# A change to a kernel

A Trainium2 kernel in Tile. Each change is traced through the code before it is run; then its result is given, and at the end why.

## The inputs

From the reference program:

~~~python
D_MODEL = 1024
BATCH = 1
SEQ = 512
DEPTH = 2
GRID_W = 64
CTX_LEN = 256
N_MIXERS = 3
Q_BLOCK = 128
ROPE_THETA = 10000.0
NORM_EPS = 1e-6
N_MOD = 6
MLA_HEADS = 8
MLA_Q_LORA = 512
MLA_KV_LORA = 256
MLA_NOPE = 128
MLA_ROPE = 64
MLA_V = 128
CONV_WIDTH = 3
CONV_DIM = D_MODEL
GQA_HEADS = 16
GQA_KV_HEADS = 8
GQA_HEAD_DIM = 128
MOE_GROUPS = 4
MOE_EXPERTS_PER_GROUP = 8
MOE_EXPERTS = MOE_GROUPS * MOE_EXPERTS_PER_GROUP
MOE_TOP_K = 2
MOE_FF = 512
MOE_BLOCK = 128
kernel_name = "hybrid_mla_conv_gqa_hier_moe_dit"
~~~

The reference program's inputs, by name, type and shape:

~~~text
x: float32 [1, 512, 1024]
c: float32 [1, 1024]
ctx: float32 [1, 256, 1024]
c_ctx: float32 [1024]
w_mod: float32 [2, 1024, 6144]
b_mod: float32 [2, 6144]
norm_mix_g: float32 [2, 1024]
norm_ffn_g: float32 [2, 1024]
mla_w_dq: float32 [1, 1024, 512]
mla_g_q: float32 [1, 512]
mla_w_uq: float32 [1, 512, 1536]
mla_w_dkv: float32 [1, 1024, 320]
mla_g_kv: float32 [1, 256]
mla_w_ukv: float32 [1, 256, 2048]
mla_w_o: float32 [1, 1024, 1024]
conv_w_in: float32 [1, 1024, 3072]
conv_w: float32 [1, 3, 1024]
conv_w_out: float32 [1, 1024, 1024]
gqa_w_qkv: float32 [0, 1024, 4096]
gqa_q_norm_g: float32 [0, 128]
gqa_k_norm_g: float32 [0, 128]
gqa_w_o: float32 [0, 2048, 1024]
moe_w_group: float32 [2, 1024, 4]
moe_b_group: float32 [2, 4]
moe_w_expert: float32 [2, 1024, 32]
moe_b_expert: float32 [2, 32]
moe_w_gate: float32 [2, 32, 1024, 512]
moe_w_up: float32 [2, 32, 1024, 512]
moe_w_down: float32 [2, 32, 512, 1024]
final_norm_g: float32 [1024]
~~~

## The kernel

This version passes the check below. Parts that the changes do not touch are left out, as marked.

~~~python
from contextlib import ExitStack
import numpy as np
import concourse.bass as bass
import concourse.tile as tile
from concourse import mybir
from concourse._compat import with_exitstack
F32 = mybir.dt.float32
F32R = mybir.dt.float32r
BF16 = mybir.dt.bfloat16
I32 = mybir.dt.int32
AF = mybir.ActivationFunctionType
ALU = mybir.AluOpType
AX = mybir.AxisListType.X
PSUM = bass.MemoryType.PSUM
P = 128
D = 1024
SEQ = 512
# ... lines 18 to 26 left out
EXPERTS = 32
GROUPS = 4
PER = 8
FF = 512
SLOTS = 64
# ... lines 32 to 34 left out
NTAB = 5
C_ID = 0
C_IOTA = C_ID + P
# ... lines 38 to 49 left out
def _constants():
# ... lines 51 to 62 left out
    for t in range(4):
        for a in range(2):
            at = t * 32 + a * half
            k[:, C_COST + at:C_COST + at + half] = cos[a, t * P:(t + 1) * P]
            k[:, C_SINT + at:C_SINT + at + half] = sin[a, t * P:(t + 1) * P]
# ... lines 68 to 74 left out
def backbone(ctx: ExitStack, tc: tile.TileContext, A, out):
    nc = tc.nc
    sync, act, dve, pool, pe = nc.sync, nc.scalar, nc.vector, nc.gpsimd, nc.tensor
    keep = ctx.enter_context(tc.tile_pool(name="keep", bufs=1))
# ... lines 79 to 87 left out
    def split(hi, lo, src, lo_engine=dve):
        act.copy(hi, src)
        lo_engine.tensor_sub(lo, src, hi.bitcast(F32))
# ... lines 91 to 103 left out
    for r in range(2):
        act.activation(cond[:, :, r], craw[:, r, :], AF.Silu)
# ... lines 106 to 124 left out
    ident = kc[:, C_ID:C_ID + P]
    iota = kc[:, C_IOTA:C_IOTA + SEQ]
# ... lines 127 to 133 left out
    R = keep.tile([P, 4, EXPERTS, NTAB], BF16, name="R")
    posm = keep.tile([P, 4, EXPERTS], F32, name="posm")
    novi = keep.tile([1, EXPERTS], I32, name="novi")
    wayi = keep.tile([1, EXPERTS], I32, name="wayi")
# ... lines 138 to 141 left out
    def mod_product(mps, mv, j, first, last):
        for i in range(4):
            pe.matmul(mps[32 * i:32 * i + 32, :], cond[:, j, :], mv[:, i // 2, i % 2],
                      start=first, stop=last, tile_position=(0, 32 * i))
    def mod_finish(psum, macc, l, g):
        nr = 2 if (l, g) == (0, 0) else 1
        tps = psum.tile([P, 4, P], F32, tag="s1", name=f"mtp{l}{g}")
        for q in range(4):
            pe.transpose(tps[:, q, :], macc[:, :, q], ident)
# ... lines 151 to 163 left out
    def mod_steps(psum, wacc, l, v, h, blk, by_pool):
# ... lines 165 to 169 left out
        def step(j):
            w, c = mv[j // 4][:, j % 4], lat[:, j:j + 1]
            if j == 0:
                act.activation(wacc, w, AF.Identity, scale=c)
            elif by_pool:
                if j % 2:
                    dve.tensor_scalar_mul(w, w, c)
                else:
                    act.activation(w, w, AF.Identity, scale=c)
# ... lines 179 to 181 left out
        def finish():
            ps = psum.tile([P, 8], F32, tag="s1", name=f"mps{l}{v}{h}")
            wv = wacc.rearrange("k (p j) -> k p j", j=8)
            hs = slice(64 * h, 64 * h + 64)
            for j in range(8):
                pe.matmul(ps[hs, j:j + 1], wv[:, :, j], ones[:, :1], start=True, stop=True, tile_position=(0, 64 * h))
# ... lines 188 to 191 left out
    def diag_rows(diag, col, engine=dve):
        engine.tensor_mul(diag.rearrange("k (p j) -> k p j", j=8),
                       ident.unsqueeze(2).to_broadcast([P, P, 8]),
# ... lines 195 to 208 left out
    def sq_sum(dst, src, width, junk):
        act.activation(junk[:, :width], src, AF.Square, accum_out=dst)
    def norms(srcs, junk):
# ... lines 212 to 217 left out
        def step(i):
            at = 10 * (i // 2) + i % 2
            sq_sum(nrm[:, at:at + 1], srcs[i], D, junk(i))
# ... lines 221 to 223 left out
    def keep_clock(psum, tag, n, name, after=None):
        ps = psum.tile([P, 512], F32, tag=tag, name=f"idle{name}")
        if after is not None:
            pe.matmul(ps[:, :P], ones, after, start=True, stop=True)
        for i in range(n):
            pe.matmul(ps, tri_b, tri_b.unsqueeze(1).to_broadcast([P, 4, P]), start=True, stop=True)
    def transposed(tp, src):
        v = src.rearrange("t (p j) -> t j p", j=8)
        for j in range(8):
            pe.transpose(tp[j // 4][:, j % 4, :], v[:, j, :], ident)
    STEPS = SEQ // SLOTS + 1
    gates = {(l, e, i): None for l in range(DEPTH) for e in range(EXPERTS) for i in range(4)}
    downs = {}
    def load_gates(l, n, big):
        e, h, w = n // 4, n % 4 // 2, ("moe_w_gate", "moe_w_up")[n % 2]
        if e < EXPERTS:
            b = (ozblk if n % 11 in (2, 3) else big)(f"gu{l}_{n}", F32).rearrange("p (j f) -> p j f", j=4)
            sync.dma_start(b, A[w][l, e].rearrange("(p j) f -> p j f", j=8)[:, 4 * h:4 * h + 4, :])
            gates[l, e, n % 4] = b
    def load_down(l, e):
        if e < EXPERTS:
            downs[l, e] = []
            for h in range(2):
                b = wblk(f"d{l}_{e}_{h}").rearrange("p (q f) -> p q f", q=2)
                sync.dma_start(b, A["moe_w_down"][l, e][256 * h:256 * h + 256].rearrange("(q p) f -> p q f", q=2))
                downs[l, e].append(b)
    def wo_half(w, nm, dh, rawblk, blk):
# ... lines 251 to 258 left out
        def make(kh, k):
# ... lines 260 to 262 left out
            s = slice(k * 512, (k + 1) * 512)
# ... lines 264 to 268 left out
    def out_projection(psum, sp, l, hi, lo, halves, x, big, within, per_tile, begun):
# ... lines 270 to 273 left out
        for dh in range(2):
            wh, wl = halves[dh]
            for t in range(4):
                ps, done = begun.get(n) or (psum.tile([P, 512], F32, tag="s1", name=f"op{l}{dh}{t}"), [])
                for k in range(len(done), 8):
                    s = slice(k % 4 * 512, (k % 4 + 1) * 512)
# ... lines 280 to 282 left out
                if n == len(begun) // 2:
                    for h in range(2):
                        gps = psum.tile([P, 512], F32, tag="s1", name=f"g1ps{l}{h}")
                        pe.matmul(gps, ones, diag[:, h * 512:(h + 1) * 512], start=True, stop=True)
                        act.copy(g1[:, h * 512:(h + 1) * 512], gps)
                    diag_rows(diag, mcol[:, l, 5, 0, :], pool)
                if n == 3:
                    gps = psum.tile([P, 512], F32, tag="s1", name=f"g2ps{l}")
                    for h in range(2):
                        pe.matmul(gps[64 * h:64 * h + 64, :], ones[:, :64], diag[:, h * 512:(h + 1) * 512],
                                  start=True, stop=True, tile_position=(0, 64 * h))
                    act.copy(diag[:, :512], gps)
# ... lines 295 to 304 left out
    def router_parts(psum, sp, l, x, big):
        NL = GROUPS + EXPERTS
# ... lines 307 to 318 left out
        tb = big(f"rtmp{l}")
        dve.memset(tb[:, :1], 0.0)
        fparts = [big(f"fp{l}{i}", BF16).rearrange("p (w f) -> p w f", w=4) for i in range(3)]
        def part(t, w):
            return (fparts[t][:, w] if t < 3 else fparts[w][:, 3]).rearrange("k (j p) -> k j p", j=8)
        def weights():
# ... lines 325 to 328 left out
            act.copy(dg[:NL, 0:1], ps[:NL, 0:1])
            dve.tensor_scalar_mul(dg[:NL], ident[:NL, :NL], dg[:NL, 0:1])
# ... lines 331 to 333 left out
        def shifts():
# ... lines 335 to 337 left out
            act.copy(shr, ps)
        def square(t):
            if t == 0:
                hold["xn"] = big(f"xn{l}").rearrange("p (b f) -> p b f", b=2)
                hold["fT"] = tb[:, D:].rearrange("p (j t) -> p j t", j=8)
# ... lines 343 to 347 left out
        def parts_of(t, w):
            v = hold["xn"][:, t % 2].rearrange("k (p j) -> k j p", j=8)
            act.copy(part(t, w), v)
            if w < 2:
                (dve if w and t < 2 else pool).tensor_sub(v, v, part(t, w))
# ... lines 353 to 355 left out
        def turned(t):
            tp, fT = hold[t], hold["fT"]
            act.copy(fT[:, :4], tp[0])
            dve.tensor_copy(fT[:, 4:], tp[1])
        def logits(t):
# ... lines 361 to 365 left out
            act.copy(lT[:NL], ps[:NL])
        def logits_turn(t):
            lT = hold["lT", t]
            pt = hold["pt", t] = psum.tile([P, NL], F32, tag="s1", name=f"lgt{l}{t}")
            pe.transpose(pt, lT[:NL], ident[:NL, :NL])
        def logits_out(t):
            dve.scalar_tensor_tensor(lg[:, t, :], hold["pt", t], hold["r", t], shr, op0=ALU.mult, op1=ALU.add)
        def exp_tables():
            act.activation(nrm[:, 31:], ones[:, :1], AF.Exp)
        def route():
            at = [0]
            def new(*shape):
                n = int(np.prod(shape))
                v = tb[:, at[0]:at[0] + n]
                at[0] += n
                if len(shape) == 2:
                    v = v.rearrange("p (a b) -> p a b", b=shape[1])
                elif len(shape) == 3:
# ... lines 384 to 406 left out
            keep_clock(psum, "s1", 18, f"a{l}")
            cmp = new(EXPERTS, STEPS)[:1]
            th, tw = new(STEPS)[:1], new(STEPS)[:1]
            dve.tensor_scalar(th, iota[:1, :STEPS], SLOTS / 2, SLOTS / 2, op0=ALU.mult, op1=ALU.add)
            dve.tensor_scalar(tw, iota[:1, :STEPS], float(SLOTS), -float(SLOTS), op0=ALU.mult, op1=ALU.add)
# ... lines 412 to 436 left out
            keep_clock(psum, "s1", 12, f"q{l}", q.rearrange("p a b -> p (a b)"))
            dve.tensor_reduce(k, q, axis=AX, op=ALU.min)
            dve.tensor_tensor(gh, ig, wide(gk, GROUPS), op=ALU.is_equal)
            dve.tensor_tensor(o[0], ie, wide(k, PER), op=ALU.is_equal)
# ... lines 441 to 446 left out
            dve.tensor_tensor(o[1], ie, wide(k, PER), op=ALU.is_equal)
            dve.tensor_add(q, o[0], o[1])
            asg = sp.tile([P, 4, EXPERTS], BF16, tag="asg", name=f"asg{l}")
            ghe = gh.unsqueeze(3).to_broadcast([P, 4, GROUPS, PER])
            dve.tensor_mul(asg.rearrange("p t (g e) -> p t g e", g=GROUPS), deep(q), ghe)
            pp = psum.tile([P, 4, EXPERTS], F32, tag="s1", name=f"pp{l}")
            for t in range(4):
                for u in range(t + 1):
                    pe.matmul(pp[:, t, :], tri_b if u == t else ones_b, asg[:, u, :], start=u == 0, stop=u == t)
            cp = psum.tile([1, EXPERTS], F32, tag="s1", name=f"cp{l}")
            for u in range(4):
                pe.matmul(cp, ones_b[:, :1], asg[:, u, :], start=u == 0, stop=u == 3)
            keep_clock(psum, "s1", 10, f"b{l}")
            dve.tensor_reduce(gk, gq, axis=AX, op=ALU.add)
            w = [new(4, GROUPS), new(4, GROUPS)]
            for i in range(2):
                dve.tensor_mul(q, ep, o[i])
                dve.tensor_reduce(w[i].rearrange("p t g -> p (t g)"), q, axis=AX, op=ALU.add)
            p1 = new(4, EXPERTS)
            dve.scalar_tensor_tensor(p1, pp, 1.0, asg, op0=ALU.add, op1=ALU.mult)
            dve.tensor_scalar_add(posm, p1, -1.0)
            cs = new(EXPERTS)[:1]
            act.copy(cs, cp)
            def rest():
                dve.tensor_tensor(cmp, cs.unsqueeze(2).to_broadcast([1, EXPERTS, STEPS]),
                                  th.unsqueeze(1).to_broadcast([1, EXPERTS, STEPS]), op=ALU.is_gt)
                dve.tensor_reduce(cs, cmp, axis=AX, op=ALU.add)
                dve.tensor_copy(novi, cs)
                dve.tensor_scalar_min(cs, cs, 4.0)
                dve.tensor_copy(wayi, cs)
                ws_ = new(4, GROUPS)
                dve.tensor_add(ws_, w[0], w[1])
                dve.reciprocal(ws_, ws_)
                dve.tensor_mul(ws_, ws_, gh)
                dve.tensor_mul(ws_, ws_, wide(gk, GROUPS))
                for i in range(2):
                    dve.tensor_mul(w[i], w[i], ws_)
                    dve.tensor_mul(o[i], o[i], wide(w[i].rearrange("p t g -> p (t g)"), PER))
                dve.tensor_add(q, o[0], o[1])
                left = q.rearrange("p (t g) e -> p t (g e)", g=GROUPS)
                for n in range(3):
                    dve.tensor_copy(R[:, :, :, 2 + n], left)
                    if n < 2:
                        dve.tensor_sub(left, left, R[:, :, :, 2 + n])
                act.activation(cs, cs, AF.Silu)
            return rest
        return square, root, scaled, parts_of, turn, turned, logits, logits_turn, logits_out, route, part, weights, shifts, exp_tables
    def moe(l, x, big, part, weights, gain, start, step, ahead=lambda i: None):
        with ExitStack() as st:
            psum = st.enter_context(tc.tile_pool(name=f"mps{l}", bufs=1, space=PSUM))
            mp = st.enter_context(tc.tile_pool(name=f"mp{l}", bufs=1))
            tA, tB = ozblk(f"mA{l}", F32), ozblk(f"mB{l}", F32)
# ... lines 499 to 505 stand in the diff
            tab = mp.tile([P, EXPERTS + 2, 2], F32, name=f"tab{l}")
            tabh = mp.tile([P, EXPERTS, 2], F32, name=f"tabh{l}")
            sel = mp.tile([P, 2], F32, name=f"sel{l}")
            NB = 2
            def onehot(pos, first, nb, tag):
                pt = mp.tile([P, 4, nb, SLOTS], BF16, tag=f"pt{nb}", bufs=nb, name=f"pt{l}_{tag}")
                dve.tensor_tensor(pt, pos.unsqueeze(3).to_broadcast([P, 4, nb, SLOTS]),
# ... lines 513 to 520 stand in the diff
                            pe.matmul(tb[n * h:n * h + n, i, :], pt[:, t, i, :n], r[:, t, i, :],
                                      start=t == 0, stop=t == 3, tile_position=(0, n * h))
                cc = slice(c0, c0 + nb)
# ... lines 524 to 570 stand in the diff
            def weighted(y, tw, onehots=True, lo_engine=pool):
                dve.scalar_tensor_tensor(ys, y, tw[:, 1:2], g2, op0=ALU.mult, op1=ALU.mult)
                y0, y1 = yst[:, 0], yst[:, 1]
                act.copy(y0[:64], ys[:64])
                act.copy(y1[64:], ys[64:])
# ... lines 576 to 582 stand in the diff
                    cps = psum.tile([P, 512], F32, tag="c", bufs=3, name=f"c{l}_{tag}_{n}")
                    pe.matmul(cps, ohs[:, t * P:(t + 1) * P], yst[:, h], start=True, stop=True)
                    xs = x[t][:, 512 * h:512 * h + 512]
# ... lines 586 to 599 stand in the diff
                for j in range(4):
                    for h in range(2):
                        k = 4 * h + j
                        act.activation(xTo[:, k, :], tx[:, j, h], AF.Identity,
                                       bias=mcol[:, l, 3, 0, k:k + 1], scale=mcol[:, l, 4, 0, k:k + 1])
                slo, hTo = ys[:, :256], ys[:, 256:]
                for q in range(2):
                    c = slice(q * P, (q + 1) * P)
                    gu = psum.tile([P, 2, P], F32, tag="o" if q == 0 else "c", bufs=1 if q == 0 else 3, name=f"gu{l}_{tag}{q}")
                    for j in range(8):
                        j = 4 * (j % 2) + j // 2
                        for s in range(2):
                            for h in range(2):
                                pe.matmul(gu[64 * h:64 * h + 64, s], xTo[:, j, :],
                                          gates[l, e, j // 4 * 2 + s][:, j % 4, 256 * h + q * P:256 * h + (q + 1) * P],
                                          start=j == 0 and s == 0, stop=j == 7 and s == 1, tile_position=(0, 64 * h))
                    act.activation(slo[:, c], gu[:, 0], AF.Silu)
                    dve.tensor_mul(slo[:, c], slo[:, c], gu[:, 1])
                y = psum.tile([P, 512], F32, tag="ht", name=f"y{l}_{tag}")
# ... lines 619 to 625 stand in the diff
                        for h in range(2):
                            pe.matmul(y[64 * h:64 * h + 64, :], hTo[:, q * P + k // 2 * 64:q * P + k // 2 * 64 + 64],
                                      downs[l, e][k // 2][:, k % 2, 512 * h:512 * h + 512],
                                      start=k == 0, stop=k == 3, tile_position=(0, 64 * h))
                y0, y1 = yst[:, 0], yst[:, 1]
                cs = [slice(q * 256, (q + 1) * 256) for q in range(2)]
                for c in cs:
                    dve.scalar_tensor_tensor(ys[:, c], y[:, c], tab[:, EXPERTS, 1:2], g2[:, c], op0=ALU.mult, op1=ALU.mult)
                    act.copy(y0[:64, c], ys[:64, c])
                    act.copy(y1[64:, c], ys[64:, c])
                for c in cs:
                    dve.tensor_sub(y0[64:, c], ys[:64, c], y0[:64, c].bitcast(F32))
                    dve.tensor_sub(y1[:64, c], ys[64:, c], y1[64:, c].bitcast(F32))
                for q, c in enumerate(cs):
                    for t in range(4):
                        cps = psum.tile([P, 2, 256], F32, tag="c", bufs=3, name=f"c{l}_{tag}_{t}{q}")
                        for h in range(2):
                            pe.matmul(cps[:, h], ohs[:, t * P:(t + 1) * P], yst[:, h, c], start=True, stop=True)
                        xs = x[t].rearrange("k (h f) -> k h f", h=2)[:, :, c]
                        dve.tensor_add(xs, xs, cps)
# ... lines 646 to 653 stand in the diff
            def tables(b):
                es = slice(b * NB, (b + 1) * NB)
                pts[b] = onehot(posm[:, :, es], 0, NB, f"b{b}")
                def rest(n=0):
                    table(pts[b], R[:, :, es, :], NB, b * NB, f"b{b}n{n}")
                    for g in range(4):
                        dve.tensor_copy(tabh[32 * g:32 * g + 32, es], tab[64 * (g // 2):64 * (g // 2) + 32, es])
                return rest
            act.copy(g2, gain)
# ... lines 663 to 669 stand in the diff
            rest1 = tables(1)
            def ahead_of(e):
                b, j0 = e // NB + 1, 4 * (e % NB)
                if e == 0:
                    b, js, lists = 0, (range(4), range(4, 8)), range(1, 2)
                elif e == 1:
# ... lines 676 to 756 stand in the diff
            way = way_of(0)
            for e in range(EXPERTS):
                b = e // NB
# ... lines 760 to 778 stand in the diff
                weighted(y, sel, True, dve if e == EXPERTS - 1 else pool)
                if e == EXPERTS - 1:
                    start()
                    ahead(2)
                    for t in range(4):
                        combine((2 * t, 2 * t + 1), e)
                        if l == 0:
                            keep_clock(psum, "o", 2, f"c{l}{t}")
                        if t:
                            step(t - 1)
                    step(3)
                    if l == 0:
                        keep_clock(psum, "o", 8, f"d{l}")
                for n in range(4 * e + 11, 4 * e + 15):
                    load_gates(l, n, big)
                if e + 3 < EXPERTS - 1:
                    load_down(l, e + 3)
                elif e == EXPERTS - 3:
                    load_down(l, EXPERTS - 1)
                if EXPERTS - 3 <= e < EXPERTS - 1:
                    ahead(e - EXPERTS + 3)
    QW = NOPE + ROPE
    KW = KVL + ROPE
    scale = float(QW ** -0.5)
    class _PS:
        def __init__(self, singles, doubles=None):
            self.singles, self.doubles, self.n = list(singles), doubles, 0
        def tile(self, shape, dt, tag, name):
            if tag == "s2":
                return self.doubles.tile(shape, dt, tag=tag, name=name, bufs=1)
            at = self.n % sum(b for _, b in self.singles)
            self.n += 1
            for p, bufs in self.singles:
                if at < bufs:
                    return p.tile(shape, dt, tag=tag, name=name, bufs=bufs)
                at -= bufs
    st_ps, st_s2 = ExitStack(), ExitStack()
    singles = st_ps.enter_context(tc.tile_pool(name="ps0", bufs=1, space=PSUM))
    ps0 = _PS([(singles, 6)], st_s2.enter_context(tc.tile_pool(name="ps0d", bufs=1, space=PSUM)))
    ckT = [kv.tile([P, 2, NKEY], F32R, name=f"ckT{i}") for i in range(2)]
    kA = kv.tile([P, NKEY], F32R, name="kA")
    kB = kv.tile([P, NKEY], F32R, name="kB")
    kq = kv.tile([P, C_ALL - C_START], F32, name="kq")
    rq = kv.tile([P, 2, 4], F32, name="rq")
    cqT = [xblk(f"cqT{i}", F32R).rearrange("p (j t) -> p j t", j=4) for i in range(2)]
    raws, uq, ukv = {}, {}, {}
    def load_pair(hp):
        a, b = wblk(f"wu{hp}")[:, :8 * QW], wblk(f"wk{hp}")[:, :1024]
        sync.dma_start(a.rearrange("p (j f) -> p j f", j=4),
                       A["mla_w_uq"][0].rearrange("(j p) f -> p j f", p=P)[:, :, hp * 2 * QW:(hp + 1) * 2 * QW])
# ... lines 829 to 841 left out
    def split_kv(hp):
        b = raws[hp][1]
        kvS = wblk(f"kvS{hp}", F32R)
        for j in range(2):
            s = slice(j * 512, (j + 1) * 512)
            split(kvS[:, s], kvS[:, 1024 + j * 512:1024 + (j + 1) * 512], b[:, s], pool if hp else dve)
        ukv[hp] = kvS.rearrange("p (w j h s c) -> p w j h s c", w=2, j=2, h=2, s=2)
    with st_c:
# ... lines 850 to 880 left out
        dve.tensor_copy(R[:, :, :, 0], kc[:, C_PIDX:C_PIDX + 1].unsqueeze(1).to_broadcast([P, 4, EXPERTS]))
        dve.tensor_copy(R[:, :, :, 1], kc[:, C_TIDX:C_TIDX + 4].unsqueeze(2).to_broadcast([P, 4, EXPERTS]))
        xsrc = x0 + [cx[:, 0], cx[:, 1]]
        xss, xr, xtp = [], [], []
# ... lines 885 to 887 left out
        def x_root(i):
            xr.append(rstd_of(sp, xss[i], 1, D, f"xr{i}"))
        def x_turn(i):
            v = xsrc[i].rearrange("t (p j) -> t j p", j=8)
            xtp.append([ps0.tile([P, 4, P], F32, tag="s1", name=f"xtp{i}{h}") for h in range(2)])
            for j in range(8):
                pe.transpose(xtp[i][j // 4][:, j % 4, :], v[:, j, :], ident)
        def x_turned(i):
            for h, eng in ((0, act.copy), (1, dve.tensor_copy)):
                dst = xTl[:, :, i * P:(i + 1) * P] if i < 4 else xTc[:, :, (i - 4) * P:(i - 3) * P]
                eng(dst[:, 4 * h:4 * h + 4], xtp[i][h])
# ... lines 899 to 901 left out
        for i in range(6):
# ... lines 903 to 906 left out
            dve.tensor_scalar_mul(xsrc[i], xsrc[i], xr[i])
# ... lines 908 to 937 left out
        def ckv_mm(t, j):
            if t < 2:
                a, b = aHc[:, j, t * P:(t + 1) * P], aLc[:, j, t * P:(t + 1) * P]
            else:
                u = slice((t - 2) * P, (t - 1) * P)
# ... lines 943 to 946 left out
        def ckv_norm(ts_):
            ss = sp.tile([P, 2], F32, tag="ss2", bufs=2, name=f"ckss{ts_[0]}")
            for i, t in enumerate(ts_):
# ... lines 950 to 952 left out
            for i, t in enumerate(ts_):
# ... lines 954 to 956 left out
        def k_rope(t, o):
# ... lines 958 to 960 left out
            else:
                v = o[:, KVL:].rearrange("t (a h i) -> t a h i", a=2, h=2)
                at = (t - 2) * 32
                ct = ks[:, C_COST - C_KEEP + at:C_COST - C_KEEP + at + 32].rearrange("t (a i) -> t a i", a=2)
                sn = ks[:, C_SINT - C_KEEP + at:C_SINT - C_KEEP + at + 32].rearrange("t (a i) -> t a i", a=2)
# ... lines 966 to 974 left out
        def ckv_T(t):
            tp = ps0.tile([P, 2, 2 * P], F32, tag="s1", name=f"cktp{t}")
            for i in range(2):
                for j in range(2):
                    pe.transpose(tp[:, j, i * P:(i + 1) * P], ckn[t + i][:, j * P:(j + 1) * P], ident)
            ts_ = slice(t * P, (t + 2) * P)
            return ckT[0][:, :, ts_], ckT[1][:, :, ts_], tp
# ... lines 982 to 997 left out
        def cq_mm(m, j):
            ms = slice(m * P, (m + 1) * P)
# ... lines 1000 to 1002 left out
        def cq_evac(m):
            act.activation(cqT[0][:, m, :], cq[m], AF.Identity, scale=gq[:, m:m + 1])
# ... lines 1005 to 1031 left out
        for m in range(4):
# ... lines 1033 to 1037 left out
            elif m == 2:
# ... lines 1039 to 1042 left out
        for t in range(6):
            pe.transpose(kps[:, t * P:(t + 1) * P], kpe[:, t].rearrange("t c i -> t (c i)"), ident)
        act.copy(kA[:64], kps[:64, :NKEY])
        act.copy(kB[64:], kps[64:, :NKEY])
# ... lines 1047 to 1055 left out
    with tc.tile_pool(name="att", bufs=1) as sp:
# ... lines 1057 to 1060 left out
        small = posm.rearrange("p t e -> p (t e)")
# ... lines 1062 to 1066 left out
        def late(copy, rest):
            if copy is not None:
                lates[0].append(copy)
# ... lines 1070 to 1074 left out
        def q_nope(h):
# ... lines 1076 to 1080 left out
            late(lambda: act.copy(q[:, 0], ps), lambda: dve.tensor_sub(q[:, 1], ps, q[:, 0].bitcast(F32)))
        def q_rope(hp):
# ... lines 1083 to 1092 left out
            late(lambda: act.copy(rr[:, 0], ps), rest)
# ... lines 1094 to 1102 left out
        def q_planes(hp, rt):
            q = sp.tile([P, 3, SEQ], F32R, tag="qr", bufs=2, name=f"qr{hp}")
            act.copy(q[:64, 0], rt[:64])
            act.copy(q[64:, 1], rt[64:])
            act.copy(q[64:, 0], rt[:64])
            act.copy(q[:64, 1], rt[64:])
# ... lines 1109 to 1111 left out
        def values(hp, n):
# ... lines 1113 to 1116 left out
            ps = ps0.tile([P, 2, 2, P], F32, tag="s1", name=f"v{hp}_{n}")
            for i in range(2):
                tt = slice((2 * n + i) * P, (2 * n + i + 1) * P)
                for j in range(2):
                    mm3(ps[:, i], ckT[0][:, j, tt], ckT[1][:, j, tt], kvS[:, 0, j, :, 1, :], kvS[:, 1, j, :, 1, :], j == 0, j == 1)
            ns = slice(2 * n, 2 * n + 2)
            vs = [vS[2 * hp + h] for h in range(2)]
            def copies():
                for h in range(2):
                    act.copy(vs[h][:, 0, ns], ps[:, :, h])
            def rest():
                for h in range(2):
                    dve.tensor_sub(vs[h][:, 1, ns], ps[:, :, h], vs[h][:, 0, ns].bitcast(F32))
            late(copies, rest)
        def keys(h):
            kvS = ukv[h // 2]
            kT[h] = sp.tile([P, 2, NKEY], F32R, tag="kT", bufs=2, name=f"kT{h}")
            for lo_, hi_ in ((0, 512), (512, NKEY)):
# ... lines 1135 to 1139 left out
                late(lambda kh=kh, kps=kps: act.copy(kh, kps),
                     lambda kh=kh, kl=kl, kps=kps: dve.tensor_sub(kl, kps, kh.bitcast(F32)))
        cols = (slice(0, 512), slice(512, NKEY))
        prob, pT = {}, {}
        def scores(u):
            h, qt = u // 4, u % 4
            qs = slice(qt * P, (qt + 1) * P)
            hs = slice(64 * (h % 2), 64 * (h % 2) + 64)
# ... lines 1148 to 1153 left out
            for n, (lt, rt) in enumerate(ops):
# ... lines 1155 to 1172 left out
        def prob_T(u):
# ... lines 1174 to 1176 left out
            qq = slice(u % 2 * P, (u % 2 + 1) * P)
            out_ = []
            for k3 in range(2):
                tp = ps0.tile([P, 3, P], F32, tag="s1", name=f"ptp{u}{k3}")
                for k in range(3):
                    pe.transpose(tp[:, k, :], p[:, (3 * k3 + k) * P:(3 * k3 + k + 1) * P], ident)
                t = pT[u // 2][k3]
                out_.append((t[:, 0, :, qq], t[:, 1, :, qq], tp))
            return out_
        avs = {}
        def attend(f, part):
            h = f // 2
            if part == 0:
                avs[f] = ps0.tile([P, 256], F32, tag="s1", name=f"av{f}")
            av = avs[f]
            for k in range(3 * part, 3 * part + 3):
                t = pT[f][part]
                mm3(av, vS[h][:, 0, k, :], vS[h][:, 1, k, :], t[:, 0, k % 3, :], t[:, 1, k % 3, :], k == 0, k == 5)
            if part == 0:
# ... lines 1196 to 1198 left out
            hf = slice(f % 2 * 256, (f % 2 + 1) * 256)
# ... lines 1200 to 1228 left out
        def early(t, ks_):
# ... lines 1230 to 1232 left out
            for k in ks_:
                s = slice(k % 4 * 512, (k % 4 + 1) * 512)
# ... lines 1235 to 1237 left out
        waccs = (wacc, iota)
# ... lines 1239 to 1241 left out
        halves = [mod_steps(ps0, waccs[i % 2], *lv, i % 2, mod_blk(i), True)
                  for i, lv in enumerate((l, v) for l, v in [(0, v) for v in range(2, 6)] + [(1, v) for v in range(2)]
                                         for _ in range(2))]
# ... lines 1245 to 1294 left out
    ps0 = _PS([(singles, 6), (st_ps.enter_context(tc.tile_pool(name="psb", bufs=1, space=PSUM)), 2)])
    sync.dma_start(iota, A["consts"][:, C_IOTA:C_IOTA + SEQ])
# ... lines 1297 to 1299 left out
    def finish_mixer(psum, sp, l, hi, lo, w, first_half, x, second=None, begun={}):
# ... lines 1301 to 1303 left out
        _, steps1, h1, l1 = second
        (square, root, scaled, parts_of, turn, turned, logits, logits_turn, logits_out, route, part, weights,
# ... lines 1306 to 1359 left out
        return part, rest, gain
    with tc.tile_pool(name="sm0", bufs=1) as sp:
        part, rest, gain = finish_mixer(ps0, sp, 0, lambda k: oT[k // 2][:, 0, k % 2, :], lambda k: oT[k // 2][:, 1, k % 2, :],
# ... lines 1363 to 1384 left out
    moe(0, x1, big, part, rest, gain, start, step, ahead)
    with tc.tile_pool(name="ps1", bufs=1, space=PSUM) as psum_:
        ps1 = _PS([(psum_, 8)])
        with tc.tile_pool(name="sm1", bufs=1) as sp:
# ... lines 1389 to 1393 left out
            def scaling(i):
                nd[i] = sp.tile([P, P], F32, tag="nd", bufs=4, name=f"nd{i}")
                dve.tensor_scalar_mul(nd[i], ident, ry[i])
# ... lines 1397 to 1402 left out
            def turned(q):
                ts = slice(2 * q * P, (2 * q + 2) * P)
                for k in range(4):
                    for j in (2 * k, 2 * k + 1):
                        o, sc, sh = xT1[j // 4][:, j % 4, ts], mcol[:, 1, 1, 0, j:j + 1], mcol[:, 1, 0, 0, j:j + 1]
                        if k % 2 == 0:
                            act.activation(o, tps[q][k][:, j % 2, :], AF.Identity, bias=sh, scale=sc)
                        else:
                            dve.tensor_scalar(o, tps[q][k][:, j % 2, :], sc, sh, op0=ALU.mult, op1=ALU.add)
                    if k % 2:
                        for m in (k - 1, k):
                            js = slice(2 * m % 4, 2 * m % 4 + 2)
                            split(aH[m // 2][:, js, ts], aL[m // 2][:, js, ts], xT1[m // 2][:, js, ts], dve if m % 2 else pool)
# ... lines 1416 to 1433 left out
            for mm in range(8):
# ... lines 1435 to 1443 left out
                def product(s, j, ts=slice(0, SEQ)):
                    w = ws_parts[mm, s]
                    mm3(cps[s][:, ts], w[:, 0, j], w[:, 1, j], aH[j // 4][:, j % 4, ts], aL[j // 4][:, j % 4, ts],
                        j == 0, j == 7)
                if mm == 0:
                    for q in range(2):
                        for j in range(8):
                            for s in (1, 2, 0):
                                product(s, j, slice(2 * q * P, (2 * q + 2) * P))
# ... lines 1453 to 1471 left out
                act.copy(z, cps[1])
# ... lines 1473 to 1482 left out
        with tc.tile_pool(name="sm1b", bufs=1) as sp:
            part, rest, gain = finish_mixer(ps1, sp, 1, lambda k: zT[k // 2][:, 0, k % 2, :], lambda k: zT[k // 2][:, 1, k % 2, :],
# ... lines 1485 to 1496 left out
    moe(1, x1, big, part, rest, gain, begin, step_out)
    last()
    for t in range(4):
        o = ob[t // 2][:, t % 2]
        if t < 3:
            act.activation(o, o, AF.Identity, scale=ro[t])
# ... lines 1503 to 1509 left out
def kernel(**inputs):
# ... lines 1511 to 1521 left out
    outs = [nc.dram_tensor(f"out_{i}_dram", s, mybir.dt.from_np(np.dtype(d)), kind="ExternalOutput").ap()
            for i, (s, d) in enumerate(_OUTS)]
# ... lines 1524 to 1528 left out
~~~

## The check

Each version is built for the chip and then run in the instruction-level simulator with its race detector on. The run must end, and the outputs must be finite and agree with the reference within bounds. A version can fail by a data race, a semaphore race, a deadlock, NaN or inf, wrong values, a read of memory that it has not written, or a refusal by the build. The simulator fills memory that was never written with NaN and refuses most reads of bytes that still belong to an earlier tile. Tile gives a tile its slot at its first write; tiles of one tag take their slots in the order in which the code first writes them, while other ready work may be reordered; a deadlock over slots is found when the kernel is built. The race detector takes semaphore waits and drains, with what follows from them, as order. Queue order serves between TensorE's matmuls and transposes, except in the row-tile case below; on another engine it does not order a compute instruction's write after an earlier compute instruction's read, whatever the distance. It also counts as data races, when nothing orders them, two engines on one PSUM bank and 32-partition quadrant, reads included; two matmuls from different row tiles of one tiling mode into one bank and quadrant; and two Pool instructions in which different Q7 cores both read or both write the same 16 partitions, the cores being counted from each operand's start partition. A wait on an engine's compute instruction covers its earlier compute instructions. Most reads of SBUF or PSUM bytes last written under another tensor's name are refused, padding included.

## Change 1, to the kernel above

~~~diff
--- before.py
+++ after.py
@@ -499,7 +499,7 @@
             xTs = [tA[:, i * 1024:(i + 1) * 1024].rearrange("p (j s) -> p j s", j=8) for i in range(2)]
             yst = mp.tile([P, 2, 512], F32R, name=f"yst{l}")
             ohs = mp.tile([P, 512], F32R, name=f"ohs{l}")
-            sl, hT = tB[:, :256], tB[:, 256:512]
+            hT = tB[:, :256]
             g2 = tB[:, 512:1024]
             xTo = tB[:, 1024:1536].rearrange("p (j s) -> p j s", s=SLOTS)
             ys = tB[:, 1536:2048]
@@ -513,8 +513,8 @@
                                   iota[:, first:first + SLOTS].unsqueeze(1).unsqueeze(1).to_broadcast([P, 4, nb, SLOTS]),
                                   op=ALU.is_equal)
                 return pt
-            def table(pt, r, nb, c0, tag, n=SLOTS):
-                tb = psum.tile([P, nb, NTAB], F32, tag="xt", name=f"tb{l}_{tag}")
+            def table(pt, r, nb, c0, tag, n=SLOTS, bank=("xt", 1)):
+                tb = psum.tile([P, nb, NTAB], F32, tag=bank[0], bufs=bank[1], name=f"tb{l}_{tag}")
                 for i in range(nb):
                     for t in range(4):
                         for h in range(P // n):
@@ -524,47 +524,49 @@
                 dve.tensor_reduce(tab[:, cc, 0], tb[:, :, 0:2], axis=AX, op=ALU.add)
                 dve.tensor_scalar_add(tab[:, cc, 0], tab[:, cc, 0], 4096.0)
                 dve.tensor_reduce(tab[:, cc, 1], tb[:, :, 2:5], axis=AX, op=ALU.add)
-            def fetch(pt, dst, js, tag, evac=True, bank="xt", lists=range(NB)):
+            def fetch(pt, dst, js, tag, bank="xt", lists=range(NB)):
                 ns = slice(lists[0] * SLOTS, (lists[-1] + 1) * SLOTS)
                 xt = psum.tile([P, len(js), ns.stop - ns.start], F32, tag=bank, name=f"xt{l}_{tag}_{js[0]}")
-                for t in range(4):
-                    for w in range(3):
-                        for j in js:
-                            pe.matmul(xt[:, j - js[0], :], part(t, w)[:, j, :], pt[:, t].rearrange("p i s -> p (i s)")[:, ns],
-                                      start=j == js[0] and t == 0 and w == 0, stop=j == js[-1] and t == 3 and w == 2)
+                def products(ts=range(4)):
+                    for t in ts:
+                        for w in range(3):
+                            for j in js:
+                                pe.matmul(xt[:, j - js[0], :], part(t, w)[:, j, :], pt[:, t].rearrange("p i s -> p (i s)")[:, ns],
+                                          start=j == js[0] and t == 0 and w == 0, stop=j == js[-1] and t == 3 and w == 2)
                 def out_():
                     for j in js:
                         act.activation(dst[:, j, ns], xt[:, j - js[0], :], AF.Identity,
                                        bias=mcol[:, l, 3, 0, j:j + 1], scale=mcol[:, l, 4, 0, j:j + 1])
-                if not evac:
-                    return out_
-                out_()
-            def gate_up(xT, e, n, gu, between, sl=sl):
-                c = FF * n // P
+                return products, out_
+            def gate_up(xT, e, n, gu, between):
+                c = FF * n // SLOTS
                 for j in range(8):
                     for s in range(2):
                         w = gates[l, e, j // 4 * 2 + s]
-                        for h in range(P // n):
-                            pe.matmul(gu[n * h:n * h + n, s, :], xT[:, j, :n], w[:, j % 4, c * h:c * h + c],
-                                      start=j == 0 and s == 0, stop=j == 7 and s == 1, tile_position=(0, n * h))
+                        for h in range(SLOTS // n):
+                            at = 64 * s + n * h
+                            pe.matmul(gu[at:at + n, :c], xT[:, j, :n], w[:, j % 4, c * h:c * h + c],
+                                      start=j == 0, stop=j == 7, tile_position=(0, at))
                     if j in between:
                         between[j]()
-                act.activation(sl[:, :c], gu[:, 0, :], AF.Silu)
-                dve.tensor_mul(sl[:, :c], sl[:, :c], gu[:, 1, :])
-            def h_T(n, tag, sl=sl, hT=hT):
-                c = FF * n // P
-                tp = psum.tile([P, 256], F32, tag="ht", name=f"htp{l}_{tag}")[:, :c]
-                for q in range(c // P):
-                    pe.transpose(tp[:, q * P:(q + 1) * P], sl[:, q * P:(q + 1) * P], ident)
-                act.copy(hT[:, :c], tp)
-            def down(e, n, y, hT=hT):
+                for i in range(2):
+                    cs = slice(i * c // 2, (i + 1) * c // 2)
+                    act.activation(ys[:64, cs], gu[:64, cs], AF.Silu)
+                    dve.tensor_mul(ys[:64, cs], ys[:64, cs], gu[64:, cs])
+            def h_T(n, tag):
+                nb = 4 * n // SLOTS
+                tp = psum.tile([P, 256], F32, tag="ht", name=f"htp{l}_{tag}")[:, :64 * nb]
+                for q in range(nb):
+                    pe.transpose(tp[:, q * 64:(q + 1) * 64], ys[:64, q * P:(q + 1) * P], ident[:64, :64])
+                act.copy(hT[:, :64 * nb], tp)
+            def down(e, n, y):
                 d = downs[l, e]
                 for i in range(2):
                     for k in ((i, i + 2) if n == SLOTS else (i,)):
                         for h in range(2):
                             for u in (range(1) if n == SLOTS else range(2)):
                                 at = 64 * h + n * u
-                                s = k % 2 * P + k // 2 * 64 if n == SLOTS else n * (2 * u + k)
+                                s = k * 64 if n == SLOTS else k * 64 + u * n
                                 r = k // 2 if n == SLOTS else u
                                 pe.matmul(y[at:at + n, :], hT[:, s:s + n], d[r][:, k % 2, 512 * h:512 * h + 512],
                                           start=k == 0, stop=k == (3 if n == SLOTS else 1), tile_position=(0, at))
@@ -576,7 +578,7 @@
                 if onehots:
                     dve.tensor_scalar(ohs, iota, tw[:, 0:1], None, op0=ALU.is_equal)
                 lo_engine.tensor_sub(y0[64:], ys[:64], y0[:64].bitcast(F32))
-                lo_engine.tensor_sub(y1[:64], ys[64:], y1[64:].bitcast(F32))
+                dve.tensor_sub(y1[:64], ys[64:], y1[64:].bitcast(F32))
             def combine(ns, tag):
                 for n in ns:
                     t, h = n // 2, n % 2
@@ -586,14 +588,14 @@
                     dve.tensor_add(xs, xs, cps)
             def block(e, pos, first, tag):
                 pt = onehot(pos, first, 1, tag)
-                xr = psum.tile([P, 512], F32, tag="xt", name=f"xr{l}_{tag}")
+                xr = psum.tile([P, 512], F32, tag="gu", name=f"xr{l}_{tag}")
                 for t in range(4):
                     for w in range(3):
                         for h in range(2):
                             pe.matmul(xr[64 * h:64 * h + 64, :], pt[:, t, 0, :], part(t, w)[:, 4 * h:4 * h + 4, :],
                                       start=t == 0 and w == 0, stop=t == 3 and w == 2, tile_position=(0, 64 * h))
                 act.copy(ys, xr)
-                table(pt, R[:, :, e:e + 1, :], 1, EXPERTS, tag)
+                table(pt, R[:, :, e:e + 1, :], 1, EXPERTS, tag, bank=("c", 3))
                 tx = psum.tile([P, 4, 2, SLOTS], F32, tag="ht", name=f"tx{l}_{tag}")
                 for j in range(4):
                     pe.transpose(tx[:, j], ys[:, j * P:(j + 1) * P], ident)
@@ -619,7 +621,7 @@
                 dve.tensor_scalar(ohs, iota, tab[:, EXPERTS, 0:1], None, op0=ALU.is_equal)
                 for q in range(2):
                     c = slice(q * P, (q + 1) * P)
-                    tp = psum.tile([P, P], F32, tag="xt", name=f"htp{l}_{tag}{q}")
+                    tp = psum.tile([P, P], F32, tag="gu", name=f"htp{l}_{tag}{q}")
                     pe.transpose(tp, slo[:, c], ident)
                     act.copy(hTo[:, c], tp)
                     for k in (q, q + 2):
@@ -646,8 +648,8 @@
             def further(e):
                 nv = nc.values_load(novi[0:1, e:e + 1], min_val=0, max_val=STEPS)
                 po = mp.tile([P, 4, 1], F32, tag="po", name=f"po{l}_{e}")
-                dve.tensor_scalar_add(po, posm[:, :, e:e + 1], -float(2 * SLOTS))
-                with tc.For_i(4, nv, 1):
+                dve.tensor_scalar_add(po, posm[:, :, e:e + 1], -float(SLOTS))
+                with tc.For_i(3, nv, 1):
                     dve.tensor_scalar_add(po, po, -float(SLOTS))
                     block(e, po, 0, f"q{e}")
             pts = {}
@@ -663,7 +665,8 @@
             load_gates(l, 9, big)
             rest = tables(0)
             for h in range(2):
-                fetch(pts[0], xTs[0], range(4 * h, 4 * h + 4), "b0", bank="xt" if h else "o", lists=range(1))
+                for f in fetch(pts[0], xTs[0], range(4 * h, 4 * h + 4), "b0", bank="xt" if h else "o", lists=range(1)):
+                    f()
             weights()
             keep_clock(psum, "gu", 0, f"e{l}")
             load_gates(l, 10, big)
@@ -676,81 +679,64 @@
                     js, lists = (range(4), range(4, 8)), range(NB)
                 else:
                     js, lists = (range(j0, j0 + 4),), range(NB)
-                if b < EXPERTS // NB:
-                    for k, j in enumerate(js):
-                        fetch(pts[b], xTs[b % 2], j, f"b{b}", bank=("xt", "o")[k], lists=lists)
-            def expert(e, n, y):
+                if b == EXPERTS // NB:
+                    return (lambda: None,) * 2
+                for k, j in enumerate(js):
+                    products, out_ = fetch(pts[b], xTs[b % 2], j, f"b{b}", bank=("o", "xt")[k - len(js)], lists=lists)
+                    if k < len(js) - 1:
+                        products()
+                        out_()
+                products(range(3))
+                return lambda: products(range(3, 4)), out_
+            def expert(e, n, y, left, out_):
                 b, i = e // NB, e % NB
                 between = {}
                 if e:
-                    between[5] = lambda: combine(range(3), f"{e - 1}n{n}")
-                gu = psum.tile([P, 2, 256], F32, tag="gu", name=f"gu{l}_{e}_{n}")[:, :, :FF * n // P]
+                    between[4] = lambda: combine(range(4, 6), f"{e - 1}n{n}")
+                gu = psum.tile([P, 512], F32, tag="gu", name=f"gu{l}_{e}_{n}")
                 gate_up(xTs[b % 2][:, :, SLOTS * i:SLOTS * i + SLOTS], e, n, gu, between)
                 dve.tensor_copy(sel, (tab if n == SLOTS else tabh)[:, e])
+                left()
                 if e:
-                    combine(range(3, 7), f"{e - 1}n{n}")
+                    combine(range(6, 8), f"{e - 1}n{n}")
                 else:
-                    keep_clock(psum, "o", 6, f"g{l}{n}")
+                    keep_clock(psum, "o", 3, f"g{l}{n}")
                 h_T(n, f"{e}n{n}")
-                if e:
-                    combine(range(7, 8), f"{e - 1}n{n}")
+                out_()
                 down(e, n, y)
-            def expert_more(e, y, blocks):
+            def expert_more(e, y, n, left, out_, tag):
                 b, i = e // NB, e % NB
-                tag = f"{e}v{len(blocks)}{blocks[-1][1]}"
-                xos = (xTo, tB[:, :512].rearrange("p (j s) -> p j s", s=SLOTS))
-                slo, hTo = ys[:, :256], ys[:, 256:]
-                pto = {}
-                def start_block(k):
-                    pto[k] = onehot(posm[:, :, e:e + 1], blocks[k][0], 1, f"o{tag}{k}")
-                def fetch_block(k):
-                    n = blocks[k][1]
+                pto = onehot(posm[:, :, e:e + 1], SLOTS, 1, f"o{tag}")
+                def fetch_more():
                     for h, bank in enumerate(("o", "ht")):
-                        xt = psum.tile([P, 4, n], F32, tag=bank, name=f"xo{l}_{tag}{k}{h}")
+                        xt = psum.tile([P, 4, n], F32, tag=bank, name=f"xo{l}_{tag}{h}")
                         for t in range(4):
                             for w in range(3):
                                 for j in range(4):
-                                    pe.matmul(xt[:, j], part(t, w)[:, 4 * h + j, :], pto[k][:, t, 0, :n],
+                                    pe.matmul(xt[:, j], part(t, w)[:, 4 * h + j, :], pto[:, t, 0, :n],
                                               start=j == 0 and t == 0 and w == 0, stop=j == 3 and t == 3 and w == 2)
                         for j in range(4):
                             m = 4 * h + j
-                            act.activation(xos[k][:, m, :n], xt[:, j], AF.Identity,
+                            act.activation(xTo[:, m, :n], xt[:, j], AF.Identity,
                                            bias=mcol[:, l, 3, 0, m:m + 1], scale=mcol[:, l, 4, 0, m:m + 1])
-                    table(pto[k], R[:, :, e:e + 1, :], 1, EXPERTS + k, f"o{tag}{k}", n)
-                def gates_of(k, between, *out_):
-                    n = blocks[k][1] if k < len(blocks) else SLOTS
-                    x_ = xos[k] if k < len(blocks) else xTs[b % 2][:, :, SLOTS * i:SLOTS * i + SLOTS]
-                    gu = psum.tile([P, 2, 256], F32, tag=("gu", "o")[k % 2], name=f"gu{l}_{tag}{k}")[:, :, :FF * n // P]
-                    gate_up(x_, e, n, gu, between, *out_)
-                def end_of(k):
-                    n = blocks[k][1]
-                    def down_():
-                        dve.tensor_scalar(ohs, iota, tab[:, EXPERTS + k, 0:1], None, op0=ALU.is_equal)
-                        yo = psum.tile([P, 512], F32, tag="xt", name=f"yo{l}_{tag}{k}")
-                        down(e, n, yo, hTo)
-                        weighted(yo, tab[:, EXPERTS + k], False, dve)
-                    return {1: lambda: h_T(n, f"{tag}{k}", slo, hTo), 3: down_,
-                            6: lambda: combine(range(2), f"{tag}{k}")}
-                start_block(0)
-                fetch_block(0)
-                between = {}
-                if e:
-                    for m, ns in ((1, (0, 3)), (3, (3, 6)), (5, (6, 8))):
-                        between[m] = lambda ns=ns: combine(range(*ns), f"{e - 1}o{tag}")
-                for k in range(len(blocks)):
-                    if k + 1 < len(blocks):
-                        start_block(k + 1)
-                        between[4] = lambda k=k: fetch_block(k + 1)
-                    gates_of(k, between, slo)
-                    between = end_of(k)
-                    if k:
-                        combine(range(2, 5), f"{tag}{k - 1}")
-                        between[2] = lambda k=k: combine(range(5, 8), f"{tag}{k - 1}")
-                gates_of(len(blocks), between)
+                    table(pto, R[:, :, e:e + 1, :], 1, EXPERTS, f"o{tag}", n, ("c", 3))
+                left()
+                out_()
+                fetch_more()
+                gu = psum.tile([P, 512], F32, tag="gu", name=f"guo{l}_{tag}")
+                gate_up(xTo, e, n, gu, {4: lambda: combine(range(4, 8), f"{e - 1}o{tag}")} if e else {})
+                def down_():
+                    dve.tensor_scalar(ohs, iota, tab[:, EXPERTS, 0:1], None, op0=ALU.is_equal)
+                    yo = psum.tile([P, 512], F32, tag="c", bufs=3, name=f"yo{l}_{tag}")
+                    down(e, n, yo)
+                    weighted(yo, tab[:, EXPERTS], False, dve)
+                gu = psum.tile([P, 512], F32, tag="o", name=f"gu{l}_{tag}")
+                gate_up(xTs[b % 2][:, :, SLOTS * i:SLOTS * i + SLOTS], e, SLOTS, gu,
+                        {1: lambda: h_T(n, f"{tag}"), 3: down_, 6: lambda: combine(range(2), f"{tag}")})
                 dve.tensor_copy(sel, tab[:, e])
-                combine(range(2, 5), f"{tag}{len(blocks) - 1}")
+                combine(range(2, 5), f"{tag}")
                 h_T(SLOTS, f"{tag}p")
-                combine(range(5, 8), f"{tag}{len(blocks) - 1}")
+                combine(range(5, 8), f"{tag}")
                 down(e, SLOTS, y)
             def way_of(e):
                 return nc.values_load(wayi[0:1, e:e + 1], min_val=0, max_val=4)
@@ -760,19 +746,21 @@
                 tc.switch_hint({g: way for g in mybir.ALL_ENGINES}, 5, f"way{l}_{e}")
                 if e == 0:
                     rest()
-                ahead_of(e)
+                left, out_ = ahead_of(e)
+                if e:
+                    combine(range(4), f"{e - 1}")
                 y = psum.tile([P, 512], F32, tag="y", name=f"y{l}_{e}")
                 after = tables(b + 2) if e % 2 and b + 2 < EXPERTS // NB else lambda: None
+                if e + 1 < EXPERTS:
+                    next_way = way_of(e + 1)
                 for arm in tc.Switch(way, 5, hint=f"way{l}_{e}"):
                     if arm < 2:
-                        expert(e, (SLOTS // 2, SLOTS)[arm], y)
-                    elif arm < 4:
-                        expert_more(e, y, ((SLOTS, (SLOTS // 2, SLOTS)[arm - 2]),))
+                        expert(e, (SLOTS // 2, SLOTS)[arm], y, left, out_)
                     else:
-                        expert_more(e, y, ((2 * SLOTS, SLOTS), (SLOTS, SLOTS)))
+                        expert_more(e, y, SLOTS // 2 if arm == 2 else SLOTS, left, out_, f"{e}v{arm}")
+                    if arm == 4:
                         further(e)
-                if e + 1 < EXPERTS:
-                    way = way_of(e + 1)
+                way = next_way
                 if e == 0:
                     rest1()
                 after()
~~~

### Trace

1. Hunks in order.
 - `hT` moves to `tB[:, :256]` and `sl` goes.
 - `table` takes a PSUM tag and bufs.
 - `fetch` returns `products, out_`. `gate_up` stacks gate and up on partitions 0-63 and 64-127 of one bank and writes into `ys[:64]`. `h_T` and `down` get new indices.
 - `weighted` moves one subtraction from Pool to VectorE.
 - `block` moves `xr` and `htp` to "gu" and its table to "c".
 - `further` starts at 3 with an offset of 64.
 - The first fetch calls both closures. `ahead_of` leaves a quarter of the last fetch for the arms.
 - `expert` and `expert_more` are rewritten; arm 4 now takes one extra block plus `further`.
 - The loop moves `combine(range(4))` and `way_of(e + 1)` ahead of the Switch.

2. `gate_up`, n=64: c=512*64//64=512, h only 0, `at = 64 * s + n * h` gives 0 and 64. The output is `gu[0:64, :512]` and `gu[64:128, :512]`, one 2 KiB bank. For n=32: c=256, at=0,32,64,96, each its own quadrant. Does `start=j == 0`, now set for every s, clear another group's bits? The Trainium skill's PSUM page gives the zero region as bank × written quadrants. The s and h groups lie in separate quadrants, so no group clears another. The row tile is 0 throughout.

3. Evacuation: `act.activation(ys[:64, cs], gu[:64, cs], AF.Silu)`, then `dve.tensor_mul(ys[:64, cs], ys[:64, cs], gu[64:, cs])`. VectorE's read of half 0 and ScalarE's read of half 1 are in the same bank. ScalarE is on quadrants 0-1 and VectorE on quadrants 2-3, so there is no collision. Is the operand pair legal? One input is SBUF at partition 0, the other PSUM at 64. The skill's VectorE page compares start partitions of SBUF inputs only, and only one tensor comes from PSUM. Legal.

4. `h_T`: nb=4 for n=64, 2 for n=32. Transposing `ys[:64, q*P:(q+1)*P]` with `ident[:64, :64]` gives [128, 64] at column q*64, at most 256 columns, which fits `hT`. This is the shape relation of `pe.transpose(pt, lT[:NL], ident[:NL, :NL])`. All 64 input rows are written: for n=32 the two h blocks fill rows 0-31 and 32-63, columns 0-255.

5. `down`, n=64: `s = k * 64` selects ff = 128k+p, against `d[k//2][:, k%2]`, ff = 256(k//2)+128(k%2)+p. Equal. For n=32: row block u holds ff 256u + column, so `hT` column k*64+32u+m is ff 256u+128k+p. The weight is `d[u][:, k%2]`, ff 256u+128k+p. Equal. Starts come at k=0, which is issued first in both cases, and the last k is 3 or 1.

6. Reuse of `ys`. In `expert`, `weighted` of e-1 has read `ys` before this expert's Silu writes it. In `expert_more` the first `gate_up` writes h into `ys`. The second has `{1: h_T, 3: down_, 6: combine}`: h_T reads at j=1, `weighted(yo, ...)` overwrites at j=3 and makes `yst`, and the final Silu writes the primary h after j=7. Does that lose a value? No: `weighted` copies and subtracts into `yst` before the Silu in program order, and Tile tracks these accesses.

7. Combines of e-1. Outer 0..3; `expert`: 4,5 at j=4 and 6,7 after; `expert_more`: 4..7 at j=4 of its first `gate_up`, before `down_` rewrites `ohs` and `yst`. Eight in each arm. The extra block's combine covers 0-1, 2-4, 5-7: eight, before the outer `weighted(y, sel, ...)`. e=0 has none pending. e=31 keeps its final eight.

8. Blocks. Arms 0/1 hold one list. Arms 2/3 add positions 64..95 or 64..127. Arm 4 adds 64..127, then `further`. `po = posm - 64`, then minus 64 on the first trip: position 128 becomes 0. The old arm covered 128..191 itself and its loop began at 4 with 192 as first position; the new loop begins at 3 with 128. Arm 4 means novi≥4, so old trips at 4,5 become new trips at 3,4,5 with offsets 128,192,256. The count agrees.

9. Split fetch. `("o", "xt")[k - len(js)]`: two halves give o then xt, one half gives xt. `products(range(3))` runs t=0..2 outside, with `start` at t=0. Each arm runs t=3 with `stop`, then `out_`. `return lambda: products(range(3, 4)), out_` is a tuple with the last `products` bound; e=30 and 31 return two no-ops. Does another tile in an arm want the single "xt" slot while it is live? Arms use: "gu" for gu, "ht" for tp, "c" for combine, `yo` and tables, "o" for xo and the second gu. `block` now uses "gu", "c", "ht", "o". The only default "xt" tables are `rest`, `rest1` and `after`, all outside the Switch: `rest()` before `ahead_of(0)`, the others after the arms. No slot cycle there. All five arms call both closures.

10. "o" in the arms: the first-half fetch for e=0,1 has `out_()` already called before the Switch. `expert_more` reads xo out by ScalarE before the second gu takes "o". "c" has 3 slots; `yo` is read by `weighted` before the next combine needs more. `block`: xr in "gu" is copied to `ys` before htp; tx in "ht" is read before y. The bank count is xt, ht, o, gu, y plus three c: 8.

11. `xTs` data. e=0 finishes list 1 of `xTs[0]` inside its arms and reads only columns 0-63; e=1 reads 64-127. e=1 fills `xTs[1]`, read from e=2. e=2 writes `xTs[0]` rows j 0-3 and e=3 j 4-7, both read by e=4. `pts`: tag pt2, 2 slots; `tables(2)` at e=1 takes pts[0]'s slot, whose last read is t=3 in the arms of e=0. `tables(3)` at e=3 takes pts[1]'s, last read in the arms of e=1. Ordered.

12. `next_way` is loaded before the Switch and used in the next trip; for e=31 the old value remains bound and unused. One more live register per engine; the register budget is not printed, but the growth is one. `weighted`: `y1[:64]` from `ys[64:]` and `y1[64:]`, both inputs starting at 64, legal on VectorE. The Pool stream only loses an instruction.

13. Unwritten reads: `tab[:, EXPERTS]` is filled by the extra table (2×64 or 4×32 rows) before `down_`; `sel` is copied in every arm. `tB[:, 256:512]` has no remaining reader. Names such as `sl` and `evac` have no remaining use.

14. Weighing: no fault follows from the printed lines. The riskiest new access is the accumulation on the xt tile that spans the Switch; it closes by `left()` and `out_()` in every arm and by the move of the arms' xt users to "gu" and "c". The residual risk is the builder's treatment of tiles and registers across the Switch. The forecast is a pass.

Verdict before the run: it passes the check (chance of passing: 81 in 100).

### Result

The version passed the check. It also gave the right result on a Trainium2 chip.

## Why change 1 passed

A near version deadlocked:

~~~text
DeadlockException: Deadlock detected!
Tile xr0_q0_5111 (needed by I-5096, BassTileLoopBlock from kernel.py::652) is waiting for a slot of tag 'xt' of pool 'mps0' (bufs=1); all of that tag's slots are held by xt0_b0_4_4165.
If the tiles on a line above must be live at the same time, raise bufs= for their tag or give some of them another tag.
  line 1512, in kernel: with tile.TileContext(nc) as tc:
~~~

From that version to this one:

~~~diff
--- before.py
+++ after.py
@@ -589,5 +589,5 @@
             def block(e, pos, first, tag):
                 pt = onehot(pos, first, 1, tag)
-                xr = psum.tile([P, 512], F32, tag="xt", name=f"xr{l}_{tag}")
+                xr = psum.tile([P, 512], F32, tag="gu", name=f"xr{l}_{tag}")
                 for t in range(4):
                     for w in range(3):
@@ -596,5 +596,5 @@
                                       start=t == 0 and w == 0, stop=t == 3 and w == 2, tile_position=(0, 64 * h))
                 act.copy(ys, xr)
-                table(pt, R[:, :, e:e + 1, :], 1, EXPERTS, tag)
+                table(pt, R[:, :, e:e + 1, :], 1, EXPERTS, tag, bank=("c", 3))
                 tx = psum.tile([P, 4, 2, SLOTS], F32, tag="ht", name=f"tx{l}_{tag}")
                 for j in range(4):
@@ -622,5 +622,5 @@
                 for q in range(2):
                     c = slice(q * P, (q + 1) * P)
-                    tp = psum.tile([P, P], F32, tag="xt", name=f"htp{l}_{tag}{q}")
+                    tp = psum.tile([P, P], F32, tag="gu", name=f"htp{l}_{tag}{q}")
                     pe.transpose(tp, slo[:, c], ident)
                     act.copy(hTo[:, c], tp)
~~~

The easiest place to break was the xt tile that stays open across the Switch. `products(range(3))` writes it before the Switch, and each arm finishes it through `left()` and `out_()`. Tag "xt" has one slot, so nothing inside an arm may ask for that tag.

The passing code keeps to this. `block` takes `xr` and its `htp` tiles from `tag="gu"` and its table from `bank=("c", 3)`. `expert_more` takes its table and `yo` from "c".

The near version left `block`'s `xr`, its table and its `htp` tiles on "xt". Its message names `xr0_q0`, the first PSUM tile of `block` in the loop of `further(0)`, waiting for the slot held by `xt0_b0_4`. That holder is likely the second-half fetch of `ahead_of(0)`, since the earlier first fetch bears the same name stem but is read out at once.

In arm 4 `out_` is called before `further(e)`, yet the slot was still held. The likely reason is that the tile's accessors lie in all five arms, so its release comes after the whole Switch. The deciding rule, that a new tile waits while all its tag's slots are held, comes from the message. The later `table` and `htp` requests would likely meet the same holder (not run separately).

The trace in hindsight. The forecast was right. Step 9 decided it: it asked whether an arm wants "xt" while the fetch tile is live, and listed the arms' tags. Step 14 named the same access as the riskiest.

No step's conclusion is found false. The list of the arms' tags in step 9 is incomplete: `fetch_more` puts only the first half of `xo` on "o" and the second on "ht", and `keep_clock` in `expert` takes "o" for e=0. Neither asks for "xt". Recounted: eight banks, eight combines per expert, row starts 0, 32, 64, 96 at n=32, and loop offsets 128, 192, 256 all agree.

Step 8 rests partly on left-out lines, where `th` and `tw` are combined into thresholds. Step 12 left the register budget open and step 14 the treatment of tiles across the Switch; the build and the simulator run settle both for this version, and the chip run gave the right result. Step 9 did not state that calling `out_` before `further(e)` is not enough to free the slot.

To carry over. When a change leaves a PSUM tile open across a Switch and finishes it in the arms, check that no tile in any arm, loops included, asks for a slot of a tag that the open tile fills, even after that arm's own last read of it.
